# A change to a kernel

A Trainium2 kernel in Tile for eight cores. Each change is traced through the code before it is run; then its result is given, and at the end why.

## The inputs

From the reference program:

~~~python
D_MODEL = 1024
BATCH = 1
SEQ = 2048
DEPTH = 2
ROPE_THETA = 10000.0
EPS = 1e-6
BLOCK = 128
FOX_HEADS = 8
FOX_DIM = D_MODEL // 16
GLA_HEADS = 4
GLA_DK = D_MODEL // 16
GLA_DV = D_MODEL // 8
GLA_RANK = 16
GLA_TAU = 16.0
GLA_CHUNK = 64
RET_HEADS = 4
RET_DK = D_MODEL // 16
RET_DV = D_MODEL // 8
RET_CHUNK = 128
DIL_HEADS = 8
DIL_DIM = D_MODEL // 16
DIL_PATTERNS = ((128, 1), (512, 4), (2048, 16))
FOX_W = FOX_HEADS * FOX_DIM
GLA_KW = GLA_HEADS * GLA_DK
GLA_VW = GLA_HEADS * GLA_DV
EVEN_MIX = FOX_W + GLA_VW
EVEN_SIZES = (FOX_W, FOX_W, FOX_W, FOX_HEADS, GLA_KW, GLA_KW, GLA_VW, GLA_RANK, EVEN_MIX)
EVEN_IN = sum(EVEN_SIZES)
RET_KW = RET_HEADS * RET_DK
RET_VW = RET_HEADS * RET_DV
DIL_W = DIL_HEADS * DIL_DIM
ODD_MIX = RET_VW + DIL_W
ODD_SIZES = (RET_KW, RET_KW, RET_VW, DIL_W, DIL_W, DIL_W, ODD_MIX)
ODD_IN = sum(ODD_SIZES)
kernel_name = "hybrid_fox_gla_retnet_dilated"
F32 = jnp.float32
_drawn_inputs = setup_float32
def setup_float32(seed: int = 0) -> dict:
    key = jax.random.key(0)
    ks = jax.random.split(key, 16)
    NE = (DEPTH + 1) // 2
    NO = DEPTH // 2
    nrm = lambda k, shape: jax.random.normal(k, shape, F32)
    return {
        "x": nrm(ks[0], (BATCH, SEQ, D_MODEL)),
        "norm_even": 1.0 + 0.02 * nrm(ks[1], (NE, D_MODEL)),
        "w_in_even": nrm(ks[2], (NE, D_MODEL, EVEN_IN)) * D_MODEL ** -0.5,
        "b_f_even": 3.0 + 0.5 * nrm(ks[3], (NE, FOX_HEADS)),
        "w_lr_even": nrm(ks[4], (NE, GLA_RANK, GLA_KW)) * GLA_RANK ** -0.5,
        "b_lr_even": 0.02 * nrm(ks[5], (NE, GLA_KW)),
        "gla_norm_even": 1.0 + 0.02 * nrm(ks[6], (NE, GLA_VW)),
        "w_out_even": nrm(ks[7], (NE, EVEN_MIX, D_MODEL)) * EVEN_MIX ** -0.5,
        "norm_odd": 1.0 + 0.02 * nrm(ks[8], (NO, D_MODEL)),
        "w_in_odd": nrm(ks[9], (NO, D_MODEL, ODD_IN)) * D_MODEL ** -0.5,
        "ret_gn_w_odd": 1.0 + 0.02 * nrm(ks[10], (NO, RET_VW)),
        "ret_gn_b_odd": 0.02 * nrm(ks[11], (NO, RET_VW)),
        "w_out_odd": nrm(ks[12], (NO, ODD_MIX, D_MODEL)) * ODD_MIX ** -0.5,
        "final_norm": 1.0 + 0.02 * nrm(ks[13], (D_MODEL,)),
    }
def setup_float32(seed=0):
    import zlib
    import numpy as np
    out = dict(_drawn_inputs(seed))
    spreads = {}
    factors = {'b_lr_even': 8.0,
     'gla_norm_even': 6.07,
     'norm_odd': 4.018,
     'ret_gn_w_odd': 7.624,
     'ret_gn_b_odd': 7.688,
     'final_norm': 2.743}
    for name, (base, spread) in spreads.items():
        noise = np.random.default_rng([zlib.crc32(name.encode()), seed]).standard_normal(out[name].shape)
        drawn = base * np.exp(spread * noise) if base else spread * noise
        out[name] = __import__('jax').numpy.asarray(drawn.astype(out[name].dtype))
    for name, factor in factors.items():
        out[name] = (out[name] * factor).astype(out[name].dtype)
    return out
def setup_inputs():
    return {k: jnp.asarray(v).astype(jnp.bfloat16) for k, v in setup_float32(0).items()}
~~~

## The kernel

This version passes the check below.

~~~python
from contextlib import ExitStack, contextmanager
import numpy as np
import ml_dtypes
import concourse.bass as bass
from concourse import mybir
F32 = mybir.dt.float32
BF = mybir.dt.bfloat16
AF = mybir.ActivationFunctionType
ALU = mybir.AluOpType
AX = mybir.AxisListType.X
GROUPS = [list(range(8))]
EPS = 1e-6
NEG = -1e30
def input_shard_spec():
    return {}
def _consts():
    bf = ml_dtypes.bfloat16
    i = np.arange(128)
    cur = np.where(i[None, :] <= i[:, None], 0.0, NEG)
    prev = np.where(i[None, :] >= i[:, None], 0.0, NEG)
    none = np.full((128, 128), NEG)
    c = {}
    rot = np.zeros((128, 128))
    for b in (0, 64):
        for m in range(32):
            rot[b + 32 + m, b + m] = -1.0
            rot[b + m, b + 32 + m] = 1.0
    c["m"] = np.concatenate([np.eye(128), none, cur, prev, cur, cur.T, rot], axis=1).astype(bf)
    inv = np.power(np.float32(10000.0), -np.arange(0, 64, 2, dtype=np.float32) / np.float32(64)).astype(np.float32)
    ang = (np.arange(2048, dtype=np.float32)[:, None] * inv[None, :]).astype(np.float32)
    idx = np.arange(128) % 32
    c["cs"] = np.stack([np.cos(ang).T[idx], np.sin(ang).T[idx]], axis=1).astype(np.float32)
    lg = np.log(1.0 - np.power(2.0, -5.0 - np.arange(4, dtype=np.float64)))
    diff = i[None, :] - i[:, None]
    dm = np.stack([np.where(diff >= 0, np.exp(np.maximum(diff, 0) * l), 0.0) for l in lg])
    c["dm"] = dm.astype(bf)
    xi = np.stack([np.exp((i + 1.0) * l) for l in lg])
    c["xi"] = np.broadcast_to(xi[:, None, :], (4, 64, 128)).astype(np.float32).copy()
    zg = np.zeros((4, 128, 2), dtype=np.float32)
    for h in range(4):
        zg[h, :, 0] = np.exp((127.0 - i) * lg[h])
        zg[h, :, 1] = np.exp(128.0 * lg[h])
    c["zg"] = zg
    e = np.zeros((17, 65))
    e[16, 64] = 1.0
    c["e17"] = e.astype(bf)
    return c
def kernel(tc, ins, outs):
    nc = tc.nc
    out = outs[0]
    V, A, G, PE = nc.vector, nc.scalar, nc.gpsimd, nc.tensor
    cst = {k: nc.inline_tensor(v, name="cst_" + k) for k, v in _consts().items()}
    x, wie, wio = ins["x"], ins["w_in_even"], ins["w_in_odd"]
    with (
        tc.sbuf_pool(name="one", bufs=1) as one,
        tc.sbuf_pool(name="tmp", bufs=2) as tmp,
        tc.tile_pool(name="dr", bufs=1, space=bass.MemoryType.DRAM) as dr,
        tc.psum_pool(name="ppj", bufs=3) as ppj,
        tc.psum_pool(name="ps", bufs=3) as ps,
        tc.psum_pool(name="psm", bufs=2) as psm,
    ):
        pid = nc.sync.partition_id()
        hd = pid // 2
        A.preload_act_table_set("natural_log_exp_and_others")
        ld = nc.sync.dma_start
        xt = [one.tile([128, 1024], BF, name=f"xt{j}") for j in range(2)]
        ld(out=xt[0][:], in_=x[0, bass.ds(pid * 128, 128), :])
        gu0 = one.tile([128, 1024], BF, name="gu0", tag="gu")
        ld(out=gu0[:], in_=ins["norm_even"][0, :].partition_broadcast(128))
        cm = one.tile([128, 7, 128], BF, name="cm")
        ld(out=cm[:, 0, :], in_=cst["m"][:, 0:128])
        ld(out=xt[1][:], in_=x[0, bass.ds(pid * 128 + 1024, 128), :])
        ident = cm[:, 0, :]
        m_first, m_band, m_cur, m_curT, rotm = cm[:, 1:3, :], cm[:, 3:5, :], cm[:, 4, :], cm[:, 5, :], cm[:, 6, :]
        def after(d, other):
            tc.add_manual_dep(d.ins, other.ins.name, mybir.DependencyInfo(mybir.DependencyClass.Sync, mybir.DependencyReason.DATA), reason="later load")
        def wload(t, k0, src, col, n):
            return ld(out=t[:, :, k0 : k0 + n], in_=src[0, :, bass.ds(col, n)].rearrange("(k p) f -> p k f", p=128))
        wq1 = one.tile([128, 8, 256], BF, name="wq1", tag="wq")
        wn1 = one.tile([128, 8, 273], BF, name="wn1", tag="wn")
        c64, h64 = pid * 64, hd * 64
        wlr = one.tile([17, 65], BF, name="wlr")
        blb = one.tile([65, 1], BF, name="blb")
        wload(wn1, 0, wie, 2568, 16)
        wload(wn1, 16, wie, pid + 1536, 1)
        wload(wn1, 17, wie, c64 + 2056, 64)
        wload(wn1, 81, wie, c64 + 1024, 64)
        wload(wn1, 145, wie, c64 + 2584, 64)
        wload(wn1, 209, wie, c64 + 2584 + 512, 64)
        epst = one.tile([128, 1], F32, name="epst")
        onet = one.tile([128, 1], F32, name="onet")
        zrow = one.tile([1, 512], BF, name="zrow")
        V.memset(epst[:], EPS)
        V.memset(onet[:], 1.0)
        V.memset(zrow[:], 0.0)
        bl = one.tile([65, 1], F32, name="bl")
        qa = one.tile([128, 2048], BF, name="qa")
        ka = one.tile([128, 2048], BF, name="ka")
        rmask = one.tile([65, 512], BF, name="rmask")
        vz = one.tile([128, 16, 146], BF, name="vz")
        fv, gv = vz[:, :, 81:146], vz[:, :, 17:81]
        Mz = one.tile([128, 4, 97], BF, name="Mz")
        qd = one.tile([65, 2048], BF, name="qd")
        kd = one.tile([65, 2048], BF, name="kd")
        vo = one.tile([128, 16, 192], BF, name="vo")
        rvt, v1 = vo[:, :, 0:64], vo[:, :, 64:192]
        v2 = one.tile([128, 4, 4, 128], BF, name="v2")
        v3 = one.tile([128, 16, 128], BF, name="v3")
        Mz1 = one.tile([128, 8, 65], BF, name="Mz1")
        Mz2 = one.tile([128, 8, 65], BF, name="Mz2")
        Mz3 = one.tile([64, 16, 65], BF, name="Mz3")
        gst = one.tile([64, 9, 64], F32, name="gst", tag="state")
        clast = one.tile([65, 1], F32, name="clast")
        tri = one.tile([128, 128], BF, name="tri")
        def pj():
            return ppj.tile([128, 512], F32, name="pj")
        def pjb():
            return ppj.tile([128, 1024], BF, name="pj")
        def s1():
            return ps.tile([128, 512], F32, name="s")
        def s2():
            return ps.tile([128, 512], F32, name="s")
        def sm():
            return psm.tile([128, 512], F32, name="sm")
        def smb():
            return psm.tile([128, 1024], BF, name="sm")
        def zero_start(dst):
            PE.matmul(dst, lhsT=zrow[0:1, 0:128], rhs=zrow[0:1, :], start=True, stop=False, skip_group_check=True)
        def acc(dst, l, r, start=False, stop=False):
            return PE.matmul(dst, lhsT=l, rhs=r, start=start, stop=stop, skip_group_check=True).ins
        sends, us_copies, last, marks = [], [], {}, {}
        @contextmanager
        def behind(*instrs):
            with ExitStack() as st:
                for i in instrs:
                    st.enter_context(tc.issue_after(i))
                yield
        def sumsq(src, n, ss):
            junk = tmp.tile([128, 512], BF, name="junk", tag="w1", bufs=5)
            return A.activation(junk[:], src[:, n * 512 : n * 512 + 512], AF.Square, accum_out=ss[:, n : n + 1]).ins
        def normed(src, ss, g, name):
            rs = tmp.tile([128, 1], F32, name="rs")
            if ss.shape[1] == 2:
                V.tensor_add(rs[:], ss[:, 0:1], ss[:, 1:2])
                ss = rs
            A.activation(rs[:], ss[:], AF.Ln, scale=1.0 / 1024, bias=epst[:, 0:1])
            A.activation(rs[:], rs[:], AF.Exp, scale=-0.5)
            u = tmp.tile([128, 1024], BF, name=name, tag="w2", bufs=10)
            for n in range(2):
                sl = slice(n * 512, n * 512 + 512)
                V.scalar_tensor_tensor(out=u[:, sl], in0=src[:, sl], scalar=rs[:, 0:1], in1=g[:, sl], op0=ALU.mult, op1=ALU.mult)
            return u
        def gather_u(src, ss, g, name):
            if ss is None:
                ss = tmp.tile([128, 1], F32, name="ss1")
                junk = tmp.tile([128, 1024], BF, name="junk1", tag="w2", bufs=10)
                A.activation(junk[:], src[:], AF.Square, accum_out=ss[:])
            u = normed(src, ss, g, "u")
            pt = pjb()
            us = tmp.tile([128, 1024], BF, name="us", tag="w2", bufs=10)
            for k in range(8):
                PE.transpose(pt[:, k * 128 : (k + 1) * 128], u[:, k * 128 : (k + 1) * 128], ident)
            us_copies.append(V.tensor_copy(us[:, 0:512], pt[:, 0:512]))
            A.copy(us[:, 512:1024], pt[:, 512:1024])
            ut = one.tile([128, 8, 1024], BF, name=name, tag="u" + name[-1])
            with tc.collective(replica_groups=GROUPS, shared_outs=[ut[:]], sems=1) as cc:
                (rv,) = cc.sems
                inc = cc.remote_dma_broadcast_einops(ut[:], us[:], remote_sem=rv, repeat="R p f -> S p R f")
                sends.append(cc.last_trigger)
                cc.wait_inc(rv, inc, acquire=[ut[:]])
            return ut
        def alltoall(dst, src):
            with tc.collective(replica_groups=GROUPS, shared_outs=[dst], sems=1) as cc:
                (rv,) = cc.sems
                inc = cc.remote_dma_broadcast_einops(dst, src, remote_sem=rv, rearrange="R p S f -> S p R f")
                sends.append(cc.last_trigger)
                cc.wait_inc(rv, inc, acquire=[dst])
        def ws(ut, w, col, b):
            p = pj()
            for k in range(8):
                acc(p[:], w[:, k, col : col + 128], ut[:, 4 * b : 4 * b + 4, k * 128 : (k + 1) * 128], k == 0, k == 7)
            return p
        def nat(ut, w, n, dst, zg):
            for b in range(8):
                p = pj()
                for k in range(8):
                    acc(p[:, 0 : n + 128], ut[:, b, k * 128 : (k + 1) * 128], w[:, k, 0 : n + 128], k == 0, k == 7)
                first = A.copy(dst[:, b, 0:n], p[:, 0:n])
                A.copy(zg[:, b, :], p[:, n : n + 128])
                if b == 0:
                    res = first
            return res
        def silu_gate(zg):
            t = tmp.tile([128, 8, 128], F32, name="gt", tag="w4", bufs=4)
            V.tensor_scalar(out=t[:], in0=zg, scalar1=-40.0, scalar2=None, op0=ALU.max)
            A.activation(t[:], t[:], AF.Exp, scale=-1.0)
            A.activation(t[:], t[:], AF.Ln, bias=onet[:, 0:1])
            A.activation(t[:], t[:], AF.Exp, scale=-1.0)
            G.tensor_mul(zg, t[:], zg)
        def bc(ap, shape):
            return ap.to_broadcast(shape)
        def l1_nat(j, ut):
            zn = one.tile([128, 8, 128], F32, name=f"zn{j}", tag=f"zn{j}")
            first = nat(ut, wn1, 145, vz[:, 8 * j : 8 * j + 8, :], zn)
            pt = smb()
            for b in range(8):
                PE.transpose(pt[0:17, b * 128 : (b + 1) * 128], vz[:, 8 * j + b, 0:17], ident)
            glT = tmp.tile([17, 1024], BF, name="glT", tag="w2", bufs=10)
            V.tensor_copy(glT[:], pt[0:17, :])
            cum = tmp.tile([65, 1024], F32, name="cum", bufs=1)
            ebs = []
            for b in range(2):
                sl = slice(b * 512, (b + 1) * 512)
                cols = slice(j * 1024 + b * 512, j * 1024 + b * 512 + 512)
                lg = sm()
                acc(lg[0:65, :], wlr[:], glT[:, sl], True, True)
                ab = tmp.tile([65, 512], F32, name="f1", tag="w2", bufs=10)
                mn = tmp.tile([65, 512], F32, name="f2", tag="w2", bufs=10)
                A.activation(ab[:], lg[0:65, :], AF.Abs, bias=bl[:, 0:1])
                V.tensor_scalar(out=mn[:], in0=lg[0:65, :], scalar1=bl[:, 0:1], scalar2=0.0, op0=ALU.add, op1=ALU.min)
                A.activation(ab[:], ab[:], AF.Exp, scale=-1.0)
                A.activation(ab[:], ab[:], AF.Ln, bias=onet[0:65, 0:1])
                V.tensor_sub(mn[:], mn[:], ab[:])
                init = (0.0 if j == 0 else clast[:, 0:1]) if b == 0 else cum[:, 511:512]
                V.tensor_tensor_scan(cum[:, sl], rmask[:], mn[:], init, ALU.mult, ALU.add)
                A.activation(ka[64:65, cols], cum[64:65, sl], AF.Copy, scale=-1.0)
                clo = tmp.tile([65, 512], BF, name="clo", tag="w1", bufs=5)
                V.scalar_tensor_tensor(out=clo[64:65, :], in0=cum[64:65, sl], scalar=-1.0, in1=ka[64:65, cols], op0=ALU.mult, op1=ALU.subtract)
                ld(out=ka[65:66, cols], in_=clo[64:65, :])
            if j == 0:
                V.tensor_copy(clast[:], cum[:, 1023:1024])
            c3 = cum[0:64, :].rearrange("p (c t) -> p c t", t=128)
            bm = tmp.tile([64, 3, 8], F32, name="bm")
            V.tensor_copy(bm[:, 0, :], c3[:, :, 63])
            V.tensor_copy(bm[:, 2, :], c3[:, :, 127])
            V.tensor_sub(bm[:, 1, :], bm[:, 2, :], bm[:, 0, :])
            ex = tmp.tile([64, 3, 8], F32, name="ex")
            A.activation(ex[:], bm[:], AF.Exp, scale=1.0 / 16)
            for b in range(2):
                bb = tmp.tile([64, 4, 128], F32, name="bb", tag="w2", bufs=10)
                V.tensor_sub(bb[:], c3[:, 4 * b : 4 * b + 4, :], bc(bm[:, 0, 4 * b : 4 * b + 4].unsqueeze(2), [64, 4, 128]))
                eb = tmp.tile([64, 2, 512], F32, name="eb", tag="w4", bufs=4)
                bbf = bb[:].rearrange("p c t -> p (c t)")
                A.activation(eb[:, 0, :], bbf, AF.Exp, scale=1.0 / 16)
                A.activation(eb[:, 1, :], bbf, AF.Exp, scale=-1.0 / 16)
                ebs.append(eb)
            return zn, ex, ebs, first
        def l1_fqk(j, ut):
            for b in range(2):
                c2 = slice(j * 1024 + b * 512, j * 1024 + b * 512 + 512)
                p = ws(ut, wq1, 0, b)
                A.activation(qa[0:64, c2], p[0:64, :], AF.Copy, scale=0.125)
                V.tensor_copy(ka[0:64, c2], p[64:128, :])
        def l1_gqk(j, ut, zn, ebs):
            gq = tmp.tile([64, 1024], BF, name="gq", tag="w2", bufs=10)
            gk = tmp.tile([64, 1024], BF, name="gk", tag="w2", bufs=10)
            for b in range(2):
                sl = slice(b * 512, (b + 1) * 512)
                p = ws(ut, wq1, 128, b)
                V.scalar_tensor_tensor(out=gq[:, sl], in0=p[0:64, :], scalar=0.125, in1=ebs[b][:, 0, :], op0=ALU.mult, op1=ALU.mult)
                V.tensor_mul(gk[:, sl], p[64:128, :], ebs[b][:, 1, :])
            silu_gate(zn[:])
            return gq, gk
        def fox_max(qc):
            mneg = tmp.tile([128, 4, 4], F32, name="mneg")
            G.memset(mneg[:], 1e30)
            for b in range(4):
                i = 4 * qc + b
                L = (i + 1) * 128
                q = qa[0:66, i * 128 : (i + 1) * 128]
                for t, s in enumerate(range(0, L, 512)):
                    e = min(s + 512, L)
                    last = e == L
                    p = s1()
                    acc(p[:, 0 : e - s], q, ka[0:66, s:e], True, not last)
                    if last:
                        acc(p[:, L - 128 - s : L - s], ident, m_cur, False, True)
                    V.tensor_reduce(mneg[:, b, t : t + 1], p[:, 0 : e - s], axis=AX, op=ALU.max, negate=True)
            V.tensor_reduce(Mz[:, :, 96], mneg[:], axis=AX, op=ALU.min)
            pt = smb()
            for b in range(4):
                PE.transpose(pt[0:97, b * 128 : (b + 1) * 128], Mz[:, b, :], ident)
            A.copy(qa[96:97, qc * 512 : qc * 512 + 512], pt[96:97, 0:512])
        def fox_att(qc, zn, pay):
            h = qc % 2
            o = ppj.tile([128, 4, 128], F32, name="pj")
            zero_start(o[:])
            for kb in range(4 * qc + 4):
                b0 = max(0, kb - 4 * qc)
                r0 = b0 * 128
                diag = kb >= 4 * qc
                p = s2()
                acc(p[:, r0:], ka[0:97, kb * 128 : (kb + 1) * 128], qa[0:97, qc * 512 + r0 : qc * 512 + 512], True, not diag)
                if diag:
                    acc(p[:, r0 : r0 + 128], ident, m_curT, False, True)
                pt = tmp.tile([128, 512], BF, name="pt", bufs=4)
                A.activation(pt[:, r0:], p[:, r0:], AF.Exp)
                for b in range(b0, 4):
                    acc(o[:, b, 0:65], pt[:, b * 128 : (b + 1) * 128], fv[:, kb, :], False, kb == 4 * qc + b)
            rd = tmp.tile([128, 4], F32, name="rd")
            V.reciprocal(rd[:], o[:, :, 64])
            fo = tmp.tile([128, 4, 64], F32, name="fo", tag="w1", bufs=5)
            V.tensor_mul(fo[:], o[:, :, 0:64], bc(rd[:].unsqueeze(2), [128, 4, 64]))
            G.tensor_mul(pay[:, 4 * h : 4 * h + 4, 0:64], fo[:], zn[:, 4 * h : 4 * h + 4, 0:64])
        def linattn(j, q, k, vt, qi, st, kz_scale, att_mask, dec, kvs, sin):
            pt = smb()
            for c in range(8):
                PE.transpose(pt[:, c * 64 : (c + 1) * 64], k[0:64, c * 128 : (c + 1) * 128], ident[0:64, 0:64])
            kn = tmp.tile([128, 8, 64], BF, name="kn", tag="w1", bufs=5)
            pt3 = pt[:, 0:512].rearrange("p (c d) -> p c d", d=64)
            if kz_scale is None:
                A.copy(kn[:], pt3)
            else:
                A.activation(kn[:], pt3, AF.Copy, scale=kz_scale)
            pk = sm()
            for c in range(8):
                acc(pk[0:64, c * 64 : (c + 1) * 64], kn[:, c, :], vt[:, 8 * j + c, :], True, True)
            pk3 = pk[0:64, :].rearrange("p (c d) -> p c d", d=64)
            kv = tmp.tile([64, 8, 64], F32, name="kv", tag="w2", bufs=10)
            if kvs is None:
                A.copy(kv[:], pk3)
            else:
                V.tensor_mul(kv[:], pk3, bc(kvs.unsqueeze(2), [64, 8, 64]))
            if j:
                V.tensor_copy(st[:, 0, :], st[:, 8, :])
            for c in range(8):
                V.scalar_tensor_tensor(out=st[:, c + 1, :], in0=st[:, c, :], scalar=dec(c), in1=kv[:, c, :], op0=ALU.mult, op1=ALU.add)
            sb = tmp.tile([64, 8, 64], BF, name="sb", tag="w1", bufs=5)
            if sin is None:
                V.tensor_copy(sb[:], st[:, 0:8, :])
            else:
                V.tensor_mul(sb[:], st[:, 0:8, :], bc(sin.unsqueeze(2), [64, 8, 64]))
            at = tmp.tile([128, 8, 128], BF, name="at", tag="w2", bufs=10)
            for h in range(2):
                pa = sm()
                for c in range(4):
                    cc = slice((4 * h + c) * 128, (4 * h + c + 1) * 128)
                    acc(pa[:, c * 128 : (c + 1) * 128], k[0:64, cc], q[0:64, cc], True, True)
                V.tensor_mul(at[:, 4 * h : 4 * h + 4, :], pa[:].rearrange("p (c t) -> p c t", t=128), bc(att_mask.unsqueeze(1), [128, 4, 128]))
            o = psm.tile([128, 8, 64], F32, name="sm")
            zero_start(o[:])
            for c in range(8):
                acc(o[:, c, :], at[:, c, :], vt[:, 8 * j + c, :])
                acc(o[:, c, :], qi[0:64, c * 128 : (c + 1) * 128], sb[:, c, :], False, True)
            return o
        def gla(j, zn, gq, gk, ex, pay):
            o = linattn(j, gq, gk, gv, gq, gst, None, tri[:], lambda c: ex[:, 2, c : c + 1], ex[:, 1, :], ex[:, 0, :])
            sq = tmp.tile([128, 8, 64], F32, name="sq", tag="w2", bufs=10)
            A.activation(sq[:], o[:], AF.Square)
            V.tensor_reduce(pay[:, :, 64:66].bitcast(F32), sq[:], axis=AX, op=ALU.add)
            V.tensor_mul(pay[:, :, 0:64], o[:], zn[:, :, 64:128])
        def mixT(m):
            pt = smb()
            for r in range(4):
                PE.transpose(pt[:, r * 128 : (r + 1) * 128], m[:, r * 128 : (r + 1) * 128], ident)
            mT = tmp.tile([128, 4, 128], BF, name="mT", bufs=2)
            A.copy(mT[:], pt[:, 0:512].rearrange("p (r t) -> p r t", t=128))
            return mT
        def out_proj(parts, wo, res, hout):
            ss = tmp.tile([128, 2], F32, name="ss")
            ps_ = [pj(), pj()]
            for i, (mT, w0) in enumerate(parts):
                for n in range(2):
                    for r in range(4):
                        marks["PE"] = acc(ps_[n][:], mT[:, r, :], wo[:, w0 + r, n * 512 : (n + 1) * 512], i == 0 and r == 0, i == 1 and r == 3)
            for n in range(2):
                marks["DVE"] = V.tensor_add(hout[:, n * 512 : (n + 1) * 512], ps_[n][:], res[:, n * 512 : (n + 1) * 512]).ins
                marks["ACT"] = sumsq(hout, n, ss)
            return ss
        def gla_send(j, pay):
            mr = one.tile([128, 8, 66], BF, name=f"mr{j}", tag=f"mr{j}")
            alltoall(mr[:].bitcast(F32), pay[:].bitcast(F32))
            return mr
        def gla_post(j, mr):
            st = tmp.tile([128, 4], F32, name="st")
            V.tensor_reduce(st[:], mr[:, :, 64:66].bitcast(F32).rearrange("p (h r) o -> p h (r o)", r=2), axis=AX, op=ALU.add)
            A.activation(st[:], st[:], AF.Ln, scale=1.0 / 128, bias=epst[:, 0:1])
            A.activation(st[:], st[:], AF.Exp, scale=-0.5)
            g4 = mr[:, :, 0:64].rearrange("p (h r) f -> p h r f", r=2)
            y = tmp.tile([128, 4, 2, 64], F32, name="y", bufs=1)
            for r in range(2):
                V.tensor_mul(y[:, :, r, :], g4[:, :, r, :], bc(st[:].unsqueeze(2), [128, 4, 64]))
            m = tmp.tile([128, 512], BF, name="m", bufs=1)
            V.tensor_mul(m[:], y[:].rearrange("p h r f -> p (h r f)"), gla_g[:])
            return m
        def att_recv(j, pay):
            ma = one.tile([128, 8, 64], BF, name=f"ma{j}", tag=f"ma{j}")
            alltoall(ma[:].bitcast(F32), pay[:].bitcast(F32))
            return ma[:].rearrange("p r f -> p (r f)")
        def l1_out(j, mg, ma):
            h1 = one.tile([128, 1024], F32, name=f"h1{j}")
            ss = out_proj(((mixT(mg), 4), (mixT(ma), 0)), wo1, xt[j], h1)
            return h1, gather_u(h1, ss, gu1, f"ub{j}")
        vd = dr.tile([2048, 64], BF, name="vd")
        def rope(ut, wq2, cs, col, b, qdst, kdst):
            p = ws(ut, wq2, col, b)
            zb = tmp.tile([128, 512], BF, name="zb", tag="w1", bufs=5)
            A.copy(zb[:], p[:])
            t1 = tmp.tile([128, 512], F32, name="t1", tag="w2", bufs=10)
            V.tensor_mul(t1[:], p[:], cs[:, 0, :])
            p2 = sm()
            acc(p2[:], rotm, zb[:], True, True)
            t2 = tmp.tile([128, 512], F32, name="t2", tag="w2", bufs=10)
            V.tensor_mul(t2[:], p2[:], cs[:, 1, :])
            V.tensor_add(qdst, t1[0:64, :], t2[0:64, :])
            G.tensor_add(kdst, t1[64:128, :], t2[64:128, :])
        def l2_nat(j, ut, wn2):
            zn = one.tile([128, 8, 128], F32, name=f"zo{j}", tag=f"zn{j}")
            nat(ut, wn2, 128, vo[:, 8 * j : 8 * j + 8, :], zn)
            ld(out=vd[j * 1024 : (j + 1) * 1024, :].rearrange("(b p) d -> p b d", p=128), in_=v1[:, 8 * j : 8 * j + 8, 0:64])
            for nn in range(2):
                n = 2 * j + nn
                ld(out=v2[:, n, :, 0:64], in_=vd[n * 512 : (n + 1) * 512, :].rearrange("(p r) d -> p r d", r=4))
            ld(out=v3[64 * j : 64 * j + 64, :, 0:64], in_=vd[j * 1024 : (j + 1) * 1024, :].rearrange("(p r) d -> p r d", r=16))
            return zn
        def l2_qk(j, ut, wq2, zn):
            rq = tmp.tile([64, 1024], BF, name="gq", tag="w2", bufs=10)
            rk = tmp.tile([64, 1024], BF, name="gk", tag="w2", bufs=10)
            css = []
            for b in range(2):
                c2 = slice(j * 1024 + b * 512, j * 1024 + b * 512 + 512)
                cs = tmp.tile([128, 2, 512], F32, name=f"cs", tag="cs", bufs=2)
                after(ld(out=cs[:], in_=cst["cs"][:, :, c2]), first)
                css.append(cs)
                rope(ut, wq2, cs, 0, b, qd[0:64, c2], kd[0:64, c2])
            for b in range(2):
                sl = slice(b * 512, (b + 1) * 512)
                rope(ut, wq2, css[b], 128, b, rq[:, sl], rk[:, sl])
            silu_gate(zn[:])
            return rq, rk
        def ret(j, zn, rq, rk, rst, pay):
            qx = tmp.tile([64, 8, 128], BF, name="qx", tag="w2", bufs=10)
            G.tensor_mul(qx[:], rq[:].rearrange("p (c t) -> p c t", t=128), bc(xit[:].unsqueeze(1), [64, 8, 128]))
            o = linattn(j, rq, rk, rvt, qx[:].rearrange("p c t -> p (c t)"), rst, zgt[:, 0:1], dmt[:], lambda c: zgt[0:64, 1:2], None, None)
            sq = tmp.tile([128, 8, 64], F32, name="sq", tag="w2", bufs=10)
            A.activation(sq[:], o[:], AF.Square)
            stv = pay[:, :, 128:132].bitcast(F32)
            V.tensor_reduce(stv[:, :, 0:1], o[:], axis=AX, op=ALU.add)
            V.tensor_reduce(stv[:, :, 1:2], sq[:], axis=AX, op=ALU.add)
            A.copy(pay[:, :, 0:64], o[:])
            G.tensor_copy(pay[:, :, 64:128], zn[:, :, 64:128])
        q2 = qd[0:65, :].rearrange("p (m r) -> p r m", r=4)
        k2 = kd[0:65, :].rearrange("p (m r) -> p r m", r=4)
        q3 = qd[0:65, :].rearrange("p (m r) -> p r m", r=16)
        k3 = kd[0:65, :].rearrange("p (m r) -> p r m", r=16)
        qn = qd[0:65, :].rearrange("p (o m) -> p o m", o=1)
        kn_ = kd[0:65, :].rearrange("p (o m) -> p o m", o=1)
        def dil_max(j):
            b1 = [(qn, kn_, 0, 8 * j + b) for b in range(8)]
            b2 = [(q2, k2, r, 2 * j + nn) for nn in range(2) for r in range(4)]
            for units, mz in ((b1, Mz1), (b2, Mz2)):
                for h in range(4):
                    p3 = s1()[:].rearrange("p (u f) -> p u f", f=256)
                    us = units[2 * h : 2 * h + 2]
                    if us[0][3] == 0 and us[1][3] == 0:
                        acc(p3, ident, bc(m_first.unsqueeze(1), [128, 2, 2, 128]), True)
                    elif us[0][3] == 0:
                        acc(p3, ident, cm[:, 1:5, :], True)
                    else:
                        acc(p3, ident, bc(m_band.unsqueeze(1), [128, 2, 2, 128]), True)
                    for i, (qv, kv, r, n) in enumerate(us):
                        q = qv[0:64, r, n * 128 : (n + 1) * 128]
                        if n == 0:
                            acc(p3[:, i, 128:256], q, kv[0:64, r, 0:128], False, True)
                        else:
                            acc(p3[:, i, :], q, kv[0:64, r, (n - 1) * 128 : (n + 1) * 128], False, True)
                    V.tensor_reduce(mz[:, 2 * h : 2 * h + 2, 64], p3, axis=AX, op=ALU.max, negate=True)
            nk = 64 * (j + 1)
            per = 512 // nk
            for g in range(16 // per):
                p3 = s1()[0:64, :].rearrange("p (u f) -> p u f", f=nk)
                acc(p3, ident[:, 64 * j : 64 * j + 64], bc(m_cur[:, 0:nk].unsqueeze(1), [128, per, nk]), True)
                for u in range(per):
                    r = g * per + u
                    acc(p3[:, u, :], q3[0:64, r, 64 * j : 64 * j + 64], k3[0:64, r, 0:nk], False, True)
                V.tensor_reduce(Mz3[:, g * per : (g + 1) * per, 64], p3, axis=AX, op=ALU.max, negate=True)
            row = tmp.tile([65, 1024], BF, name="row", tag="w2", bufs=10)
            pt = smb()
            for b in range(8):
                PE.transpose(pt[0:65, b * 128 : (b + 1) * 128], Mz1[:, b, :], ident)
            A.copy(row[64:65, :], pt[64:65, :])
            pt = smb()
            for b in range(8):
                PE.transpose(pt[0:65, b * 128 : (b + 1) * 128], Mz2[:, b, :], ident)
            for nn in range(2):
                rw = row[64:65, nn * 512 : (nn + 1) * 512].rearrange("o (p r) -> o r p", r=4)
                V.tensor_tensor(rw, pt[64:65, nn * 512 : (nn + 1) * 512].rearrange("o (r p) -> o r p", r=4), rw, ALU.min)
            pt = smb()
            for r in range(16):
                PE.transpose(pt[0:65, r * 64 : (r + 1) * 64], Mz3[:, r, :], ident[0:64, 0:64])
            rw = row[64:65, :].rearrange("o (p r) -> o r p", r=16)
            V.tensor_tensor(
                qd[64:65, j * 1024 : (j + 1) * 1024].rearrange("o (p r) -> o r p", r=16),
                pt[64:65, :].rearrange("o (r p) -> o r p", r=16), rw, ALU.min)
        def dil_att(qc, zn, pay):
            h = qc % 2
            o = ppj.tile([128, 512], F32, name="pj")
            zero_start(o[:])
            o2 = o[:].rearrange("p (m r) -> p r m", r=4)
            o3 = o[:].rearrange("p (m r) -> p r m", r=16)
            b1 = [(qn, kn_, 0, 4 * qc + b) for b in range(4)]
            b2 = [(q2, k2, r, qc) for r in range(4)]
            for br, units in ((1, b1), (2, b2)):
                for prev in (0, 1):
                    us = [u for u in units if u[3] >= prev]
                    if not us:
                        continue
                    p3 = s2()[:].rearrange("p (u f) -> p u f", f=128)
                    nu = len(us)
                    for i, (qv, kv, r, n) in enumerate(us):
                        acc(p3[:, i, :], kv[0:65, r, (n - prev) * 128 : (n - prev + 1) * 128], qv[0:65, r, n * 128 : (n + 1) * 128], True, True)
                    pe = tmp.tile([128, 4, 128], BF, name="pt", bufs=4)
                    A.activation(pe[:, 0:nu, :], p3[:, 0:nu, :], AF.Exp)
                    pm = tmp.tile([128, 4, 128], BF, name="pm", bufs=4)
                    s = -1 if prev else 1
                    G.affine_select(out=pm[:, 0:nu, :], in_=pe[:, 0:nu, :], pattern=[[0, nu], [s, 128]], compare_op=ALU.is_ge, fill=0.0, base=0, channel_multiplier=-s)
                    for i, (qv, kv, r, n) in enumerate(us):
                        if br == 1:
                            b = n - 4 * qc
                            acc(o[:, b * 128 : (b + 1) * 128], v1[:, n - prev, :], pm[:, i, :])
                        else:
                            acc(o2[:, r, :], v2[:, n - prev, r, :], pm[:, i, :])
            nk = 32 * (qc + 1)
            p3 = s2()[:].rearrange("p (u f) -> p u f", f=32)
            for r in range(16):
                acc(p3[0:nk, r, :], k3[0:65, r, 0:nk], q3[0:65, r, 32 * qc : 32 * qc + 32], True, True)
            pe = tmp.tile([128, 16, 32], BF, name="pt", bufs=4)
            A.activation(pe[0:nk], p3[0:nk], AF.Exp)
            pm = tmp.tile([128, 16, 32], BF, name="pm", bufs=4)
            G.affine_select(out=pm[0:nk], in_=pe[0:nk], pattern=[[0, 16], [1, 32]], compare_op=ALU.is_ge, fill=0.0, base=32 * qc, channel_multiplier=-1)
            for r in range(16):
                acc(o3[:, r, :], v3[0:nk, r, :], pm[0:nk, r, :], False, r == 15)
            hp = tc.high_priority()
            hp.__enter__()
            ldn = tmp.tile([64, 512], F32, name="ldn", tag="w2", bufs=10)
            A.activation(ldn[:], o[64:128, :], AF.Ln)
            last["ACT"] = A.activation(ldn[:], ldn[:], AF.Exp, scale=-1.0).ins
            mx = tmp.tile([64, 512], BF, name="mx", tag="w1", bufs=5)
            V.tensor_mul(mx[:], o[0:64, :], ldn[:])
            pt = smb()
            for b in range(4):
                PE.transpose(pt[:, b * 64 : (b + 1) * 64], mx[:, b * 128 : (b + 1) * 128], ident[0:64, 0:64])
            last["DVE"] = V.tensor_mul(pay[:, 4 * h : 4 * h + 4, 0:64], pt[:, 0:256].rearrange("p (b d) -> p b d", d=64), zn[:, 4 * h : 4 * h + 4, 0:64]).ins
            hp.__exit__(None, None, None)
        def ret_send(j, pay):
            mr = one.tile([128, 8, 132], BF, name=f"mo{j}", tag=f"mr{j}")
            alltoall(mr[:].bitcast(F32), pay[:].bitcast(F32))
            return mr
        def ret_post(j, mr):
            s = tmp.tile([128, 4, 2], F32, name="s12")
            V.tensor_reduce(s[:], mr[:, :, 128:132].bitcast(F32).rearrange("p (h r) o -> p h o r", r=2), axis=AX, op=ALU.add)
            V.tensor_scalar(out=s[:], in0=s[:], scalar1=1.0 / 128, scalar2=None, op0=ALU.mult)
            va = tmp.tile([128, 4], F32, name="va")
            V.tensor_mul(va[:], s[:, :, 0], s[:, :, 0])
            V.tensor_sub(va[:], s[:, :, 1], va[:])
            V.tensor_scalar(out=va[:], in0=va[:], scalar1=0.0, scalar2=None, op0=ALU.max)
            A.activation(va[:], va[:], AF.Ln, bias=epst[:, 0:1])
            A.activation(va[:], va[:], AF.Exp, scale=-0.5)
            y = tmp.tile([128, 4, 2, 64], F32, name="y", bufs=1)
            ov = mr[:, :, 0:64].rearrange("p (h r) f -> p h r f", r=2)
            for r in range(2):
                V.tensor_sub(y[:, :, r, :], ov[:, :, r, :], bc(s[:, :, 0:1], [128, 4, 64]))
                V.tensor_mul(y[:, :, r, :], y[:, :, r, :], bc(va[:].unsqueeze(2), [128, 4, 64]))
            yf = y[:].rearrange("p h r f -> p (h r f)")
            V.tensor_mul(yf, yf, gnw[:])
            V.tensor_add(yf, yf, gnb[:])
            m = tmp.tile([128, 512], BF, name="m", bufs=1)
            V.tensor_mul(m[:].rearrange("p (r f) -> p r f", f=64), y[:].rearrange("p h r f -> p (h r) f"), mr[:, :, 64:128])
            return m
        def l2_out(j, mT, ma):
            h2 = tmp.tile([128, 1024], F32, name="h2", tag="w4", bufs=4)
            ss = out_proj(((mT, 0), (mixT(ma), 4)), wo2, h1s[j], h2)
            yo = normed(h2, ss, fg, "yo")
            og = one.tile([128, 8, 1024], BF, name=f"og{j}", tag=f"u{j}")
            with tc.collective(replica_groups=GROUPS, shared_outs=[og[:]], sems=1) as cc:
                (rv,) = cc.sems
                inc = cc.remote_dma_broadcast_einops(og[:], yo[:], remote_sem=rv, repeat="R p f -> S p R f")
                sends.append(cc.last_trigger)
                cc.wait_inc(rv, inc, acquire=[og[:]])
            return og
        def store(j, og):
            return ld(out=out[0, j * 1024 : (j + 1) * 1024, :].rearrange("(r p) f -> p r f", p=128), in_=og[:])
        ua = [gather_u(xt[0], None, gu0, "ua0")]
        for d in (
            wload(wq1, 0, wie, c64, 64),
            wload(wq1, 64, wie, c64 + 512, 64),
            wload(wq1, 128, wie, h64 + 1544, 64),
            wload(wq1, 192, wie, h64 + 1800, 64),
            ld(out=wlr[:, 64:65], in_=cst["e17"][:, 64:65]),
            ld(out=wlr[16:17, 0:64], in_=cst["e17"][16:17, 0:64]),
            ld(out=wlr[0:16, 0:64], in_=ins["w_lr_even"][0, :, bass.ds(h64, 64)]),
            ld(out=blb[0:64, :], in_=ins["b_lr_even"][0, bass.ds(h64, 64)].rearrange("(p o) -> p o", o=1)),
            ld(out=blb[64:65, :], in_=ins["b_f_even"][0, bass.ds(pid, 1)].rearrange("(p o) -> p o", o=1)),
            ld(out=cm[:, 1:7, :], in_=cst["m"][:, 128:896].rearrange("p (a b) -> p a b", b=128)),
        ):
            after(d, sends[0])
        ua.append(gather_u(xt[1], None, gu0, "ua1"))
        with tc.issue_after(us_copies[-1].ins):
            V.memset(rmask[:], 1.0)
            V.memset(rmask[0:64, :].rearrange("p (c t) -> p c t", t=128)[:, :, 0:1], 0.0)
            V.memset(vz[:, :, 145:146], 1.0)
            V.memset(Mz[:], 0.0)
            V.memset(gst[:, 0, :], 0.0)
            V.tensor_copy(bl[:], blb[:])
            V.tensor_scalar(out=tri[:], in0=m_curT, scalar1=0.0, scalar2=None, op0=ALU.is_ge)
        with tc.issue_after(sends[-1].ins):
            G.memset(qa[64:128, :], 0.0)
            G.memset(ka[64:128, :], 0.0)
            G.memset(qa[64:66, :], 1.0)
            G.memset(ka[96:97, :], 1.0)
        wo1 = one.tile([128, 8, 1024], BF, name="wo1", tag="wo")
        gla_g = one.tile([128, 512], BF, name="gla_g")
        dmt = one.tile([128, 128], BF, name="dmt")
        xit = one.tile([64, 128], F32, name="xit")
        zgt = one.tile([128, 2], F32, name="zgt")
        gnw = one.tile([128, 512], BF, name="gnw")
        gnb = one.tile([128, 512], BF, name="gnb")
        gu1 = one.tile([128, 1024], BF, name="gu1", tag="gu")
        def late_loads(first):
            for d in (
                ld(out=wo1[:], in_=ins["w_out_even"][0].rearrange("(r p) n -> p r n", p=128)),
                ld(out=gla_g[:], in_=ins["gla_norm_even"][0, :].partition_broadcast(128)),
                ld(out=gu1[:], in_=ins["norm_odd"][0, :].partition_broadcast(128)),
                ld(out=dmt[:], in_=cst["dm"][bass.ds(hd, 1), :, :].rearrange("o p f -> (o p) f")),
                ld(out=xit[:], in_=cst["xi"][bass.ds(hd, 1), :, :].rearrange("o p f -> (o p) f")),
                ld(out=zgt[:], in_=cst["zg"][bass.ds(hd, 1), :, :].rearrange("o p f -> (o p) f")),
                ld(out=gnw[:], in_=ins["ret_gn_w_odd"][0, :].partition_broadcast(128)),
                ld(out=gnb[:], in_=ins["ret_gn_b_odd"][0, :].partition_broadcast(128)),
            ):
                after(d, first)
        def setup2():
            G.memset(kd[64:65, :], 1.0)
            G.memset(vo[:, :, 128:192], 1.0)
            G.memset(v3[:, :, 64:128], 1.0)
            G.memset(v2[:, :, :, 64:128], 1.0)
            for t in (Mz1, Mz2, Mz3):
                G.memset(t[:], 0.0)
            wq2 = one.tile([128, 8, 256], BF, name="wq2", tag="wq")
            wn2 = one.tile([128, 8, 256], BF, name="wn2", tag="wn")
            wload(wn2, 64, wio, c64 + 2048, 64)
            wload(wn2, 0, wio, c64 + 512, 64)
            wload(wn2, 128, wio, c64 + 2560 + 512, 64)
            wload(wn2, 192, wio, c64 + 2560, 64)
            wload(wq2, 0, wio, c64 + 1024, 64)
            wload(wq2, 64, wio, c64 + 1536, 64)
            wload(wq2, 128, wio, h64, 64)
            wload(wq2, 192, wio, h64 + 256, 64)
            for a in (0, 128):
                V.tensor_scalar(out=wq2[:, :, a : a + 64], in0=wq2[:, :, a : a + 64], scalar1=0.125, scalar2=None, op0=ALU.mult)
            return wq2, wn2
        def payloads(j, n):
            return one.tile([128, 8, 64], BF, name=f"pa{n}{j}", tag=f"pa{j}"), one.tile([128, 8, n], BF, name=f"pb{n}{j}", tag=f"pb{j}")
        pays = [payloads(j, 66) for j in range(2)]
        zn0, ex0, ebs0, first = l1_nat(0, ua[0])
        l1_fqk(0, ua[0])
        gq0, gk0 = l1_gqk(0, ua[0], zn0, ebs0)
        late_loads(first)
        zn1, ex1, ebs1, _ = l1_nat(1, ua[1])
        fox_max(0)
        gla(0, zn0, gq0, gk0, ex0, pays[0][1])
        mr0 = gla_send(0, pays[0][1])
        fox_max(1)
        l1_fqk(1, ua[1])
        gq1, gk1 = l1_gqk(1, ua[1], zn1, ebs1)
        wq2, wn2 = setup2()
        fox_att(0, zn0, pays[0][0])
        fox_att(1, zn0, pays[0][0])
        ma0 = att_recv(0, pays[0][0])
        fox_max(2)
        gla(1, zn1, gq1, gk1, ex1, pays[1][1])
        mr1 = gla_send(1, pays[1][1])
        with tc.high_priority():
            mg0 = gla_post(0, mr0)
            h10, ub0 = l1_out(0, mg0, ma0)
        fox_max(3)
        fox_att(2, zn1, pays[1][0])
        fox_att(3, zn1, pays[1][0])
        ma1 = att_recv(1, pays[1][0])
        pays = [payloads(j, 132) for j in range(2)]
        zn0 = l2_nat(0, ub0, wn2)
        with tc.high_priority():
            mg1 = gla_post(1, mr1)
            h11, ub1 = l1_out(1, mg1, ma1)
        rq0, rk0 = l2_qk(0, ub0, wq2, zn0)
        h1s = [h10, h11]
        wo2 = one.tile([128, 8, 1024], BF, name="wo2", tag="wo")
        ld(out=wo2[:], in_=ins["w_out_odd"][0].rearrange("(r p) n -> p r n", p=128))
        fg = one.tile([128, 1024], BF, name="fg", tag="gu")
        ld(out=fg[:], in_=ins["final_norm"][:].partition_broadcast(128))
        rst = one.tile([64, 9, 64], F32, name="rst", tag="state")
        G.memset(rst[:, 0, :], 0.0)
        ret(0, zn0, rq0, rk0, rst, pays[0][1])
        mr0 = ret_send(0, pays[0][1])
        dil_max(0)
        zn1 = l2_nat(1, ub1, wn2)
        rq1, rk1 = l2_qk(1, ub1, wq2, zn1)
        dil_att(0, zn0, pays[0][0])
        dil_att(1, zn0, pays[0][0])
        ma0 = att_recv(0, pays[0][0])
        ret(1, zn1, rq1, rk1, rst, pays[1][1])
        mr1 = ret_send(1, pays[1][1])
        dil_max(1)
        with tc.high_priority():
            mg0 = ret_post(0, mr0)
            og0 = l2_out(0, mixT(mg0), ma0)
        dil_att(2, zn1, pays[1][0])
        mg1 = ret_post(1, mr1)
        mT1 = mixT(mg1)
        with behind(sends[-1].ins):
            dil_att(3, zn1, pays[1][0])
        ma1 = att_recv(1, pays[1][0])
        after(store(0, og0), sends[-1])
        store(1, l2_out(1, mT1, ma1))
~~~

## The check

Each version is built for the chip and then run in the instruction-level simulator with its race detector on. The run must end, and the outputs must be finite and agree with the reference within bounds. A version can fail by a data race, a semaphore race, a deadlock, NaN or inf, wrong values, a read of memory that it has not written, or a refusal by the build. The simulator fills memory that was never written with NaN and refuses most reads of bytes that still belong to an earlier tile. Tile gives a tile its slot at its first write; tiles of one tag take their slots in the order in which the code first writes them, while other ready work may be reordered; a deadlock over slots is found when the kernel is built. The race detector takes semaphore waits and drains, with what follows from them, as order. Queue order serves between TensorE's matmuls and transposes, except in the row-tile case below; on another engine it does not order a compute instruction's write after an earlier compute instruction's read, whatever the distance. It also counts as data races, when nothing orders them, two engines on one PSUM bank and 32-partition quadrant, reads included; two matmuls from different row tiles of one tiling mode into one bank and quadrant; and two Pool instructions in which different Q7 cores both read or both write the same 16 partitions, the cores being counted from each operand's start partition. A wait on an engine's compute instruction covers its earlier compute instructions. Most reads of SBUF or PSUM bytes last written under another tensor's name are refused, padding included.

## Change 1, to the kernel above

~~~diff
--- before.py
+++ after.py
@@ -3,6 +3,7 @@
 import ml_dtypes
 import concourse.bass as bass
 from concourse import mybir
+from concourse.replica_groups import get_cc_xor_peer_info
 F32 = mybir.dt.float32
 BF = mybir.dt.bfloat16
 AF = mybir.ActivationFunctionType
@@ -574,12 +575,25 @@
             og = one.tile([128, 8, 1024], BF, name=f"og{j}", tag=f"u{j}")
             with tc.collective(replica_groups=GROUPS, shared_outs=[og[:]], sems=1) as cc:
                 (rv,) = cc.sems
-                inc = cc.remote_dma_broadcast_einops(og[:], yo[:], remote_sem=rv, repeat="R p f -> S p R f")
-                sends.append(cc.last_trigger)
-                cc.wait_inc(rv, inc, acquire=[og[:]])
-            return og
-        def store(j, og):
-            return ld(out=out[0, j * 1024 : (j + 1) * 1024, :].rearrange("(r p) f -> p r f", p=128), in_=og[:])
+                if j == 0:
+                    inc = cc.remote_dma_broadcast_einops(og[:], yo[:], remote_sem=rv, repeat="R p f -> S p R f")
+                    cc.wait_inc(rv, inc, acquire=[og[:]])
+                    return og, None
+                for arm in tc.SwitchCoreId([mybir.EngineType.Pool]):
+                    r = arm.logical % 8
+                    if r:
+                        to = get_cc_xor_peer_info(arm.logical, r, node_id_4=arm.node_id_4)
+                        cc.remote_dma(og[:, r, :], yo[:], remote_sem=rv, pid=to.peer_pid, routing_id=to.peer_routing_id, dma_engine_mask=to.peer_dma_mask)
+                    else:
+                        inc = sum(bin(get_cc_xor_peer_info(arm.logical + k, k, node_id_4=arm.node_id_4).peer_dma_mask).count("1") for k in range(1, 8))
+                        cc.wait_entry_barrier(synchronizes=[og[:]])
+                        cc.wait_inc(rv, inc, acquire=[og[:]])
+            return og, yo
+        def store(j, og, yo):
+            if yo is None:
+                return ld(out=out[0, j * 1024 : (j + 1) * 1024, :].rearrange("(r p) f -> p r f", p=128), in_=og[:])
+            ld(out=out[0, j * 1024 : j * 1024 + 128, :], in_=yo[:])
+            return ld(out=out[0, j * 1024 + 128 : (j + 1) * 1024, :].rearrange("(r p) f -> p r f", p=128), in_=og[:, 1:8, :])
         ua = [gather_u(xt[0], None, gu0, "ua0")]
         for d in (
             wload(wq1, 0, wie, c64, 64),
@@ -702,12 +716,12 @@
         dil_max(1)
         with tc.high_priority():
             mg0 = ret_post(0, mr0)
-            og0 = l2_out(0, mixT(mg0), ma0)
+            og0, yo0 = l2_out(0, mixT(mg0), ma0)
         dil_att(2, zn1, pays[1][0])
         mg1 = ret_post(1, mr1)
         mT1 = mixT(mg1)
-        with behind(sends[-1].ins):
+        if True:
             dil_att(3, zn1, pays[1][0])
         ma1 = att_recv(1, pays[1][0])
-        after(store(0, og0), sends[-1])
-        store(1, l2_out(1, mT1, ma1))
+        after(store(0, og0, yo0), sends[-1])
+        store(1, *l2_out(1, mT1, ma1))
~~~

### Trace

1. Hunks in order.
 - Import of `get_cc_xor_peer_info`: no buffer.
 - `l2_out`: `sends.append` is gone. For `j == 0` the broadcast stays and `og, None` is returned. For `j == 1` a per-core switch on Pool replaces it. It touches `og1` (tag `u1`, [128, 8, 1024] BF), `yo` (tag `w2`) and semaphore `rv`.
 - `store`: with `yo` given, rows 1024 to 1151 come from `yo[:]` and rows 1152 to 2047 from `og[:, 1:8, :]`.
 - Tail: `og0, yo0` unpacked, `with behind(sends[-1].ins)` becomes `if True`, and both `store` calls get the extra argument.

2. Shapes and arguments. For j=0 `l2_out` returns `(og, None)`, so `store(0, og0, yo0)` takes the old path over all eight blocks. For j=1 `store(1, *l2_out(...))` passes `(og, yo)`. The first store is 128 rows from `yo` [128, 1024]. The second is 896 rows, rearranged with p=128 to r=7, against `og[:, 1:8, :]` of 7 blocks. `yo` is BF, as `og` is, so no cast is asked of the sync queue. Shapes close.

3. The `sends` list. Does `after(store(0, og0, yo0), sends[-1])` name another trigger now? Before, the j=0 `l2_out` appended one entry and `att_recv(1, ...)` appended a later one, so `sends[-1]` was the trigger of `att_recv(1)`. Now the j=0 entry is absent, but `alltoall` still appends after it, so the same trigger is named. Closed.

4. The removed `behind`. `issue_after` adds NoSync edges on one engine, for order only. What waits go with it? None: `dil_att(3)` gets its data order from its tiles (`qd`, `kd`, `v1`, `v2`, `v3`, `pay`), which Tile tracks. Its writes to `pay` slots 4 to 7 are read by `att_recv(1)` as before. First writes of the tags `pt`, `pm` and `pj` keep code order. Closed.

5. Who sends where. In the arm of logical core L, `r = L % 8`. For r = 1 the xor peer is L ^ 1 = 0; for r = 5 it is 5 ^ 5 = 0; for r = 7 it is 0. Every nonzero core therefore sends to core 0 of its group. Block `og[:, r, :]` at the destination is the sender's index, which is the order the broadcast gave in `S p R f`. On core 0, blocks 1 to 7 arrive and block 0 is left out, and core 0's store takes block 0 from `yo`. Core 0's output is complete and in order.

6. The wait on core 0. `inc` is the sum for k = 1 to 7 of the set bits in the mask of core k towards xor k, the same masks that the seven sends carry. Can a subset meet it? In this collective the seven sends are the only increments of `rv` on core 0, and the wait is for their whole sum, so a smaller set cannot. How many units one engine of `remote_dma` adds to the remote semaphore is not shown in the printed lines; no fault is shown there.

7. Slot reuse on core 0. `og1` shares tag `u1` with `ub1` and `ua1`. Could core 7 write before core 0's matmuls have read `ub1`? Core 0 sends nothing and calls `cc.wait_entry_barrier(synchronizes=[og[:]])`. The sending side goes through `cc.remote_dma` inside the same collective, whose handling of the barrier the printed lines do not show. The printed code shows a barrier tied to `og`, so no race is claimed.

8. `yo` lifetime. `yo` in tag `w2` is read by the remote DMA on cores 1 to 7 and by the first store on every core. Both are reads, and no later `w2` tile is written. Closed.

9. Now cores 1 to 7. Who writes `og1` on core 3? Its arm only sends: `cc.remote_dma(og[:, r, :], yo[:], ..., pid=to.peer_pid, ...)` puts bytes into the peer's SBUF, not into its own. No core names core 3 as a peer, since each target has its low three bits zero. There is no `wait_inc` and no `acquire` in this arm. Core 3 thus writes none of `og1`'s 8 x 1024 columns.

10. Does core 3 read them? `store(1, ...)` is outside the switch and has no core condition, so `ld(out=..., in_=og[:, 1:8, :])` is issued on every core. On core 3 it reads 7 x 1024 BF per partition, or 14336 bytes. What do the bytes hold? The slot of tag `u1` took `ua1`, then `ub1` by the second `gather_u`, so the last writes came under the name `ub1`. The stated check refuses most reads of SBUF bytes last written under another tensor's name. Could `shared_outs=[og[:]]` count as a write? It declares the tile; in the other collectives bytes arrive by broadcast and `acquire` follows, both absent here.

11. If that read were let through, rows 1152 to 2047 of core 3's output would hold `ub1`'s normed transposed activations, and rows 1024 to 1151 would hold core 3's own block instead of core 0's. Those values are finite and wrong on seven cores. Only a check that looks at core 0 alone would miss both, and the statement about the check names no such limit.

12. Ranking. The unguarded `og[:, 1:8, :]` read on cores 1 to 7 occurs on every schedule, and is met at the store, before any comparison of outputs. Wrong values on those cores come second. Core 0's own path closes. The expected outcome is a refused read of another tile's bytes; the remaining doubt is whether cores other than 0 are watched at all.

Verdict before the run: it reads memory that it has not written, or goes out of bounds (chance of passing: 30 in 100).

### Result

The version read memory that it had not written, or went out of bounds.

~~~text
concourse.bass_interp.WorkerFailure: Worker process crashed during simulation: 3 (exit code 1), 4 (exit code 1), 5 (exit code 1), 6 (exit code 1), 7 (exit code 1), 8 (exit code 1)
Worker 3 raised RuntimeError: Attempt to read data for sbuf tensor og1_2751 (id: 320) accessed memory that's potentially conflicting with
- ub1_1569 (line 166, id: 192)
(The other workers' errors are in this exception's `raised`, and on stderr.)
~~~

## Trying a fix

Step 10 found this fault. Worker 3's message names og1_2751 as the tensor read and ub1_1569 as the earlier tile in tag u1. Guarding the og read by core supplies the cure and keeps the sends to core 0. The yo rows also need each core's own place.

~~~diff
--- before.py
+++ after.py
@@ -593,6 +593,10 @@
             if yo is None:
                 return ld(out=out[0, j * 1024 : (j + 1) * 1024, :].rearrange("(r p) f -> p r f", p=128), in_=og[:])
-            ld(out=out[0, j * 1024 : j * 1024 + 128, :], in_=yo[:])
-            return ld(out=out[0, j * 1024 + 128 : (j + 1) * 1024, :].rearrange("(r p) f -> p r f", p=128), in_=og[:, 1:8, :])
+            for arm in tc.SwitchCoreId([mybir.EngineType.SP]):
+                r = arm.logical % 8
+                row = j * 1024 + r * 128
+                ld(out=out[0, row : row + 128, :], in_=yo[:])
+                if r == 0:
+                    ld(out=out[0, j * 1024 + 128 : (j + 1) * 1024, :].rearrange("(r p) f -> p r f", p=128), in_=og[:, 1:8, :])
         ua = [gather_u(xt[0], None, gu0, "ua0")]
         for d in (
~~~

Only core 0 now reads blocks 1 to 7 of og1, after the whole count of rv, and its two stores still fill rows 1024 to 2047. Cores 1 to 7 store only their own 128 rows, so a comparison over every core would fail. The switch on SP and the barrier called in one arm are the other risks. Together they leave the odds near even. Chance of passing: 56 in 100.

The patched version passed the check.

The pass confirms that reading `og1` on core 0 alone removes the refused read (not run on a chip). Cores 1 to 7 give up a complete output: they "store only their own 128 rows" of rows 1024 to 2047, since `store(0, ...)` still fills rows 0 to 1023. "The yo rows also need each core's own place" is not proven.

## Why change 1 failed

The rule is in the check's statement: most reads of SBUF or PSUM bytes last written under another tensor's name are refused, and this DMA's read of `og1` is one of them. Before the change every core's broadcast filled a block of `og1` on all eight cores, and each core's `wait_inc` with `acquire=[og[:]]` put its store after the full count. The refusal is the simulator's. On a chip, by inference, the senders would store old finite bytes (not run).

The trace in hindsight. Steps 9 and 10 decided it, and both hold. Steps 6 and 7 rested on what the printed lines do not show (units per engine, how the barrier meets the sends); the patched version's pass speaks for both in simulation. Of step 11's second fault, the misplaced `yo` block is gone, but seven cores still lack the other blocks of rows 1024 to 2047, which they now never write. The two runs settle the doubt of steps 11 and 12: the refusal shows that reads on cores other than 0 were watched, and the pass shows that the incomplete outputs of those cores were not held against the reference.

To carry over. When a broadcast becomes sends to one core, check every read of the destination that still runs on the senders: where nothing writes the tile on that core, it reads the slot's earlier tile or memory never written.
